# A change to a kernel

A Trainium2 kernel in Tile. Each change is traced through the code before it is run; then its result is given, and at the end why.

## The inputs

From the reference program:

~~~python
D_MODEL = 1024
BATCH = 1
SEQ = 1024
DEPTH = 1
N_META = 16
BLOCK = 128
WINDOW = 128
HEAD_DIM = 64
A_HEADS = D_MODEL // 256
A_V_DIM = 2 * HEAD_DIM
A_WIDTH = A_HEADS * A_V_DIM
B_HEADS = D_MODEL // 128
B_KV_HEADS = max(1, B_HEADS // 4)
B_GROUP = B_HEADS // B_KV_HEADS
B_WIDTH = B_HEADS * HEAD_DIM
D_FF = -(-8 * D_MODEL // (3 * 256)) * 256
EPS = 1e-6
QA_W = A_HEADS * 2 * HEAD_DIM
KA_W = A_HEADS * 2 * HEAD_DIM
VA_W = A_WIDTH
QB_W = B_WIDTH
KB_W = B_KV_HEADS * HEAD_DIM
VB_W = B_KV_HEADS * HEAD_DIM
GATE_W = D_MODEL
PROJ_W = QA_W + KA_W + VA_W + QB_W + KB_W + VB_W + 2 * GATE_W
kernel_name = "hybrid_diffattn_swa_gated_encoder"
_drawn_inputs = setup_inputs
def setup_inputs(seed: int = 0) -> dict:
    key = jax.random.key(seed)
    ks = jax.random.split(key, 20)
    def w(k, shape, fan_in):
        return jax.random.normal(k, shape, jnp.float32) * (fan_in ** -0.5)
    def gain(k, shape):
        return 1.0 + 0.02 * jax.random.normal(k, shape, jnp.float32)
    return {
        "x": jax.random.normal(ks[0], (BATCH, SEQ, D_MODEL), jnp.float32),
        "meta_tokens": jax.random.normal(ks[1], (N_META, D_MODEL), jnp.float32),
        "norm_mix": gain(ks[2], (DEPTH, D_MODEL)),
        "w_in": w(ks[3], (DEPTH, D_MODEL, PROJ_W), D_MODEL),
        "lambda_q1": 0.1 * jax.random.normal(ks[4], (DEPTH, HEAD_DIM), jnp.float32),
        "lambda_k1": 0.1 * jax.random.normal(ks[5], (DEPTH, HEAD_DIM), jnp.float32),
        "lambda_q2": 0.1 * jax.random.normal(ks[6], (DEPTH, HEAD_DIM), jnp.float32),
        "lambda_k2": 0.1 * jax.random.normal(ks[7], (DEPTH, HEAD_DIM), jnp.float32),
        "subln_gain": gain(ks[8], (DEPTH, A_V_DIM)),
        "sink_logits": 0.5 * jax.random.normal(ks[9], (DEPTH, B_HEADS), jnp.float32),
        "w_branch_a": w(ks[10], (DEPTH, A_WIDTH, D_MODEL), A_WIDTH),
        "w_branch_b": w(ks[11], (DEPTH, B_WIDTH, D_MODEL), B_WIDTH),
        "w_out": w(ks[12], (DEPTH, D_MODEL, D_MODEL), D_MODEL),
        "norm_ffn": gain(ks[13], (DEPTH, D_MODEL)),
        "w_ff_gate": w(ks[14], (DEPTH, D_MODEL, D_FF), D_MODEL),
        "w_ff_up": w(ks[15], (DEPTH, D_MODEL, D_FF), D_MODEL),
        "w_ff_down": w(ks[16], (DEPTH, D_FF, D_MODEL), D_FF),
        "norm_final": gain(ks[17], (D_MODEL,)),
    }
def setup_inputs(seed=0):
    import zlib
    import numpy as np
    out = dict(_drawn_inputs(seed))
    spreads = {}
    factors = {'norm_mix': 3.231,
     'lambda_k1': 3.904,
     'lambda_q2': 4.143,
     'subln_gain': 6.242,
     'sink_logits': 64.0,
     'norm_ffn': 3.974,
     'norm_final': 8.264}
    for name, (base, spread) in spreads.items():
        noise = np.random.default_rng([zlib.crc32(name.encode()), seed]).standard_normal(out[name].shape)
        drawn = base * np.exp(spread * noise) if base else spread * noise
        out[name] = __import__('jax').numpy.asarray(drawn.astype(out[name].dtype))
    for name, factor in factors.items():
        out[name] = (out[name] * factor).astype(out[name].dtype)
    return out
~~~

## The kernel

This version passes the check below.

~~~python
from contextlib import ExitStack
from itertools import chain
import concourse.bass as bass
import concourse.tile as tile
from concourse import mybir
from concourse.masks import make_identity
from concourse._compat import with_exitstack
F32 = mybir.dt.float32
F32R = mybir.dt.float32r
I32 = mybir.dt.int32
AF = mybir.ActivationFunctionType
ALU = mybir.AluOpType
AX = mybir.AxisListType
PSUM = bass.MemoryType.PSUM
DRAM = bass.MemoryType.DRAM
P = 128
S = 1024
D = 1024
NM = 16
L = S + NM
DC = D // P
NT = S // P
HD = 64
AH = 4
BH = 8
BG = 2
FF = 2816
NF = FF // P
EPS = 1e-6
LAMBDA_INIT = 0.2
FAR = 1e32
SC = 5
N_WAIT = 3
PP2 = 2
COMBINE_POOL = (0, 1, 2, 3)
SLOTS = "sgsgsngsgsgstntnt"
S_BUFS = (3, 2)
AT_BUFS = 2
G_BUFS = 2
HOLD = 36
GT_BUFS = 4
WB_BUFS = 3
RAW_BUFS = 2
G_HEAD = 6
G_FIRST = 18
QK_BUFS = 3
W_BUFS = 2
X_BUFS = 2
T_LAG = 2
V_AT = 2
O_POOL = (0, 2, 4)
LAG = 2
E_STEPS = 1
GROUP = 2
SCHED = dict(schedule_with_timeline_sim=True)
C_QA, C_KA, C_VA, C_QB, C_KB, C_VB, C_GA, C_GB = 0, 512, 1024, 1536, 2048, 2176, 2304, 3328
@with_exitstack
def encoder_block(ctx: ExitStack, tc: tile.TileContext, x, meta, norm_mix, w_in, lq1, lk1, lq2, lk2,
                  subln, sink, w_ba, w_bb, w_o, norm_ffn, w_g, w_u, w_d, norm_final, out, dbg=None):
    nc = tc.nc
    x = x[0]
    out = out[0]
    w_in, w_ba, w_bb, w_o = w_in[0], w_ba[0], w_bb[0], w_o[0]
    w_g, w_u, w_d = w_g[0], w_u[0], w_d[0]
    def f32(ap):
        return ap.bitcast(F32)
    def pool(name, side="left", space=None, bufs=1):
        kw = {} if space is None else {"space": space}
        if space is not DRAM:
            kw["reuse_waits"] = "tile"
        cm = tc.tile_pool(name=name, bufs=bufs, side=side, **kw)
        p = cm.__enter__()
        return p, lambda: cm.__exit__(None, None, None)
    const, close_const = pool("const")
    small, close_small = pool("small", bufs=4)
    dram, close_dram = pool("dram", space=DRAM)
    def bank(p, tag, name, bufs):
        return p.tile([P, 512], F32, tag=tag, name=name, bufs=bufs)
    qa_d = [dram.tile([2, P, S], F32, name=f"qa_d{h}") for h in range(AH)]
    ka_d = [dram.tile([2, P, L], F32, name=f"ka_d{h}") for h in range(AH)]
    va_d = [dram.tile([P, 2, 9, P], F32, name=f"va_d{h}") for h in range(AH)]
    g_d = [dram.tile([P, S], F32, name=f"g_d{i}") for i in range(16)]
    ya_d = [dram.tile([P, S], F32, name=f"ya_d{h}") for h in range(4)]
    yb_d = [dram.tile([P, S], F32, name=f"yb_d{h}") for h in range(4)]
    ident = const.tile([P, P], F32, name="ident")
    make_identity(nc, ident)
    ones = const.tile([P, 1], F32, name="ones")
    nc.gpsimd.memset(ones, 1.0)
    neg_half = const.tile([P, 4], F32, name="neg_half")
    nc.gpsimd.memset(neg_half, -0.5)
    def split(hi, lo, src, lo_eng):
        nc.scalar.activation(hi, src, AF.Copy)
        lo_eng.tensor_tensor(lo, src, f32(hi), ALU.subtract)
    def rstd_of(ss, n, parts, name):
        r = small.tile([P, 1], F32, tag="rstd", name=name)
        nc.gpsimd.tensor_scalar(r[:parts], ss, 1.0 / n, EPS, ALU.mult, ALU.add)
        nc.gpsimd.tensor_tensor(r[:parts], r[:parts], neg_half[:parts, 0:1], ALU.pow)
        return r
    def row(p, src, n, name):
        t = p.tile([P, n], F32, name=name, bufs=1)
        nc.sync.dma_start(t, src.broadcast_to([P, n]))
        return t
    def normed(p, src, parts, gain, name, tag="xn", bufs=2, on_pool=False):
        xn = p.tile([P, D], F32, tag=tag, name=f"xn_{name}", bufs=bufs)
        ss = small.tile([P, 1], F32, tag="ss", name=f"ss_{name}")
        nc.scalar.activation(xn[:parts], src, AF.Square, accum_out=ss[:parts])
        r = rstd_of(ss[:parts], D, parts, f"rstd_{name}")
        if on_pool:
            nc.gpsimd.tensor_scalar(xn[:parts], src, r[:parts], 1.0, ALU.mult, ALU.mult)
            nc.gpsimd.tensor_tensor(xn[:parts], xn[:parts], gain[:parts], ALU.mult)
        else:
            nc.vector.scalar_tensor_tensor(xn[:parts], src, r[:parts], gain[:parts], ALU.mult, ALU.mult)
        return xn
    def transposed(pp, xn, parts, hi, lo, at, name):
        for b in range(2):
            pt = pp(f"ptn_{name}_{b}").rearrange("p (c t) -> p c t", c=4)
            for c in range(4):
                k = 4 * b + c
                nc.tensor.transpose(pt[:, c, :parts], xn[:parts, k * P:(k + 1) * P], ident[:parts, :parts])
            h = hi[:, 4 * b:4 * b + 4, at:at + parts]
            nc.scalar.activation(h, pt[:, :, :parts], AF.Copy)
            nc.vector.tensor_tensor(lo[:, 4 * b:4 * b + 4, at:at + parts], pt[:, :, :parts], f32(h), ALU.subtract)
    acon, close_acon = pool("acon", "right")
    hpool, close_hpool = pool("hpool", "right")
    wpool, close_wpool = pool("wpool", "right")
    stage, close_stage = pool("stage", "right")
    psum2 = None
    psum1, close_psum1 = pool("psum1", space=PSUM)
    def pp_bank(name):
        return bank(psum1, "pp", name, 3 if psum1 is not psum2 else PP2)
    hT_hi = hpool.tile([P, DC, L], F32R, name="hT_hi")
    hT_lo = hpool.tile([P, DC, L], F32R, name="hT_lo")
    Q_CHUNKS = [(0, 512), (512, 512)]
    A_CHUNKS = [(0, 352), (352, 352), (704, 336)]
    KB_CHUNKS = [(0, 256), (256, 256), (512, 256), (768, 272)]
    QB_CHUNKS = [(0, 256), (256, 256), (512, 256), (768, 256)]
    K_CHUNKS = [(0, 384), (384, 384), (768, 272)]
    queue = []
    def prep(col, name, p=None):
        w = wpool.tile([P, DC, P], F32, tag="w", name=f"w_{name}", bufs=2)
        nc.sync.dma_start(w, w_in[:, col:col + P].rearrange("(c p) n -> p c n", p=P))
        p, bufs = (p, 1) if p else (wpool, W_BUFS)
        wh = p.tile([P, DC, P], F32R, tag="wh", name=f"wh_{name}", bufs=bufs)
        wl = p.tile([P, DC, P], F32R, tag="wl", name=f"wl_{name}", bufs=bufs)
        split(wh, wl, w, nc.gpsimd)
        return wh, wl
    order = [C_KB, C_QB, C_VB]
    for h in range(AH):
        order += [C_QA + h * P, C_VA + h * P, C_KA + h * P]
        if h == 1:
            order += [C_QB + 2 * P, C_QB + 3 * P]
    order += [C_GB + i * P for i in range(8)] + [C_GA + i * P for i in range(8)]
    prepped = {}
    def ensure(n):
        while order and len(prepped) < n:
            col = order.pop(0)
            prepped[col] = prep(col, f"c{col}")
    turning_v = []
    def project_steps(col, chunks, name, evac):
        wh, wl = prepped.pop(col)
        terms = [(wh, hT_hi), (wh, hT_lo), (wl, hT_hi)]
        for at, n in chunks:
            ps = pp_bank(f"pp_{name}_{at}")
            for c in range(DC):
                for i, (a, b) in enumerate(terms):
                    nc.tensor.matmul(ps[:, :n], a[:, c, :], b[:, c, at:at + n],
                                     start=(c == 0 and i == 0), stop=(c == DC - 1 and i == 2))
                if c == DC - 1:
                    evac(ps[:, :n], at, n)
                yield
    def project(col, chunks, name, evac):
        ensure(1)
        for i, _ in enumerate(project_steps(col, chunks, name, evac)):
            if i % DC == V_AT and turning_v:
                next(turning_v[0], None)
        ensure(W_BUFS - 1)
    def evac_split(scale, consume):
        def run(ps, at, n):
            st = stage.tile([P, 2, 512], F32R, tag="qk", name="qk_stage", bufs=QK_BUFS)
            hi, lo = st[:, 0, :n], st[:, 1, :n]
            if scale is None:
                nc.scalar.activation(hi, ps, AF.Copy)
                nc.vector.tensor_tensor(lo, ps, f32(hi), ALU.subtract)
            else:
                nc.scalar.activation(hi, ps, AF.Copy, scale=scale)
                nc.vector.scalar_tensor_tensor(lo, ps, scale, f32(hi), ALU.mult, ALU.subtract)
            consume(f32(st), at, n)
        return run
    def project_v(col, name, evac):
        vt = bpool.tile([P, L + NM], F32, tag="vt", name=f"vt_{name}", bufs=1)
        project(col, K_CHUNKS, name, lambda ps, at, n: nc.scalar.copy(vt[:, at:at + n], ps))
        nc.vector.tensor_copy(vt[:, L:L + NM], vt[:, S:L])
        def turn():
            for b in range(3):
                nb = 4 if b < 2 else 1
                kp = P if b < 2 else 2 * NM
                pt = pp_bank(f"pv_{name}_{b}").rearrange("p (c t) -> p c t", c=4)
                for i in range(nb):
                    k = 4 * b + i
                    nc.tensor.transpose(pt[:kp, i, :], vt[:, k * P:k * P + kp], ident)
                evac(pt[:kp, :nb, :], 4 * b, nb, kp)
                yield
        turning_v[:] = [turn()]
    def flush_v():
        for g in turning_v:
            for _ in g:
                pass
    bpool, close_bpool = pool("bpool")
    kb = [bpool.tile([P, 2, NT, 144], F32R, name=f"kb{g}") for g in range(BG)]
    vb = [bpool.tile([P, 9, P], F32R, name=f"vb{g}") for g in range(BG)]
    def kb_consume(st, at, n):
        b0, nb = at // P, n // P
        for g in range(BG):
            rows = slice(64 * g, 64 * g + 64)
            for hl in range(2):
                for var, dst in ((0, slice(64 * hl, 64 * hl + 64)), (1, slice(64 - 64 * hl, 128 - 64 * hl))):
                    nc.sync.dma_start(f32(kb[g])[dst, var, b0:b0 + nb, 0:P],
                                      st[rows, hl, :nb * P].rearrange("p (b k) -> p b k", k=P))
                    if n % P:
                        nc.sync.dma_start(f32(kb[g])[dst, var, :, P:144],
                                          st[rows, hl, nb * P:n].unsqueeze(1).broadcast_to([64, NT, NM]))
    def vb_evac(pt, k0, nb, kp):
        for g in range(BG):
            src = pt[:, :, 64 * g:64 * g + 64]
            hi = vb[g][:kp, k0:k0 + nb, 0:64]
            lo = vb[g][:kp, k0:k0 + nb, 64:128]
            nc.scalar.activation(hi, src, AF.Copy)
            nc.vector.tensor_tensor(lo, src, f32(hi), ALU.subtract)
    def new_qb(g):
        return bpool.tile([P, 4, S], F32R, tag="qb", name=f"qb{g}", bufs=1)
    def qb_steps(g, qb, jj):
        j = 2 * g + jj
        def consume(st, at, n):
            for par in range(2):
                for hl in range(2):
                    nc.sync.dma_start(f32(qb)[64 * hl:64 * hl + 64, 2 * jj + par, at:at + n],
                                      st[64 * par:64 * par + 64, hl, :n])
        return project_steps(C_QB + j * P, QB_CHUNKS if j < 2 else Q_CHUNKS, f"qb{j}", evac_split(qbs[:, j:j + 1], consume))
    def project_qb(g, qb):
        for jj in range(2):
            ensure(1)
            for _ in qb_steps(g, qb, jj):
                pass
            ensure(W_BUFS - 1)
    def attend_b(g, t, qb):
        nm = f"{g}_{t}"
        b0, b1 = max(t - 1, 0), min(t + 2, NT)
        nb = b1 - b0
        W = nb * 144
        j0 = b0 - t + 1
        tb = tbx[:, j0:j0 + nb, :].rearrange("p j k -> p (j k)")
        st = bpool.tile([P, 4, 432], F32, tag="bs", name=f"bs_{nm}", bufs=2)
        mn = small.tile([P, 4], F32, tag="bmn", name=f"bmn_{nm}")
        dn = small.tile([P, 4], F32, tag="bdn", name=f"bdn_{nm}")
        es = small.tile([P, 4], F32, tag="bes", name=f"bes_{nm}")
        hs = slice(4 * g, 4 * g + 4)
        for r in range(4):
            ps = bank(psum1, "bs", f"bps_{nm}_{r}", 2)
            for v in range(2):
                nc.tensor.matmul(ps[:, :W], qb[:, r, t * P:(t + 1) * P],
                                 kb[g][:, v, b0:b1, :].rearrange("p b k -> p (b k)"), start=(v == 0), stop=(v == 1))
            nc.vector.tensor_tensor_reduce(st[:, r, :W], ps[:, :W], tb, 2.0 ** -(4 * g + r + 1), nsink[:, 4 * g + r:4 * g + r + 1],
                                           ALU.add, ALU.min, mn[:, r:r + 1])
        nc.vector.tensor_tensor(es, mn, sinkb[:, hs], ALU.add)
        for r in range(4):
            nc.scalar.activation(st[:, r, :W], st[:, r, :W], AF.Exp, bias=mn[:, r:r + 1], scale=-1.0,
                                 accum_out=dn[:, r:r + 1])
        nc.scalar.activation(es, es, AF.Exp)
        nc.vector.tensor_tensor(dn, dn, es, ALU.add)
        nc.vector.reciprocal(dn, dn)
        for r in range(4):
            nc.gpsimd.tensor_scalar(st[:, r, :W], st[:, r, :W], dn[:, r:r + 1], 1.0, ALU.mult, ALU.mult)
        md = bpool.tile([P, 4, 2 * NM], F32, tag="bmd", name=f"bmd_{nm}", bufs=2)
        own = (t - b0) * 144 + P
        nc.gpsimd.tensor_copy(md.rearrange("p r (a k) -> p r a k", a=2),
                              st[:, :, own:own + NM].unsqueeze(2).broadcast_to([P, 4, 2, NM]))
        def finish():
            py = bank(psum1, "by", f"bpy_{nm}", 1)
            blocks = [(k, P, (k - b0) * 144) for k in range(b0, b1)] + [(8, 2 * NM, (t - b0) * 144 + P)]
            for k, kp, o in blocks:
                pt = bank(psum1, "bt", f"bpt_{nm}_{k}", 2).rearrange("p (r t) -> p r t", r=4)
                for r in range(4):
                    nc.tensor.transpose(pt[:kp, r, :], st[:, r, o:o + P] if k < 8 else md[:, r], ident)
                tr = bpool.tile([P, 2, 4, P], F32R, tag="btr", name=f"btr_{nm}_{k}", bufs=4)
                nc.scalar.activation(tr[:kp, 0], pt[:kp], AF.Copy)
                lo = tr[:, 1] if k < 8 else tr[:NM, 0]
                nc.vector.tensor_tensor(lo, pt[:lo.shape[0]], f32(tr[:lo.shape[0], 0]), ALU.subtract)
                for hl in range(2 if k < 8 else 1):
                    nc.tensor.matmul(py, vb[g][:kp, k, :], tr[:kp, hl].rearrange("p r t -> p (r t)"),
                                     start=(k == b0 and hl == 0), stop=(k == 8))
            y1 = bpool.tile([64, 512], F32, tag="by1", name=f"by1_{nm}", bufs=2)
            nc.scalar.copy(y1, py[64:128])
            nc.vector.tensor_tensor(y1, py[0:64], y1, ALU.add)
            for jj in range(2):
                for par in range(2):
                    r = 2 * jj + par
                    nc.sync.dma_start(yb_d[2 * g + jj][64 * par:64 * par + 64, t * P:(t + 1) * P],
                                      y1[:, r * P:(r + 1) * P])
        return finish
    qb = new_qb(0)
    qbs = acon.tile([P, 4], F32, name="qbs")
    for j in range(4):
        nc.gpsimd.memset(qbs[0:64, j:j + 1], -(2.0 ** (2 * j - 2)))
        nc.gpsimd.memset(qbs[64:128, j:j + 1], -(2.0 ** (2 * j - 1)))
    gmix = bpool.tile([P, D], F32, tag="bys", name="gmix", bufs=1)
    xts, xns, done, early = {}, {}, [], []
    def load_x(t):
        xts[t] = bpool.tile([P, D], F32, tag="btr", name=f"x_{t}", bufs=4)
        if t < NT:
            nc.sync.dma_start(xts[t], x[t * P:(t + 1) * P, :])
        else:
            nc.sync.dma_start(xts[t][:NM], meta)
    def norm_x(t):
        parts = P if t < NT else NM
        i = len(done)
        done.append(t)
        tag, bufs = ("vt", 1) if i % 3 == 2 else ("bs", 2)
        xns[t] = normed(bpool, xts.pop(t)[:parts], parts, gmix, f"a{t}", tag=tag, bufs=bufs)
    def turn_x(t):
        parts = P if t < NT else NM
        transposed(lambda name: bank(psum1, "bt", name, 2), xns.pop(t), parts, hT_hi, hT_lo, t * P, f"a{t}")
    def advance(n):
        while n > 0 and early:
            g, left = early[0]
            next(g)
            n -= 1
            if left == 1:
                early.pop(0)
            else:
                early[0] = (g, left - 1)
    load_x(0)
    nc.sync.dma_start(gmix, norm_mix.broadcast_to([P, D]))
    load_x(1)
    ensure(1)
    norm_x(0)
    load_x(2)
    norm_x(1)
    turn_x(0)
    ensure(2)
    load_x(3)
    norm_x(2)
    turn_x(1)
    p_kb = project_steps(C_KB, KB_CHUNKS, "kb", evac_split(None, kb_consume))
    p_q0 = qb_steps(0, qb, 0)
    p_q1 = qb_steps(0, qb, 1)
    prepped[C_QB + P] = prep(C_QB + P, "qbx", bpool)
    early += [(p_kb, DC), (p_q0, DC), (p_q1, DC)]
    advance(E_STEPS)
    load_x(NT)
    norm_x(3)
    turn_x(2)
    advance(E_STEPS)
    load_x(4)
    norm_x(4)
    turn_x(3)
    early += [(p_kb, DC), (p_q0, DC), (p_q1, DC)]
    advance(E_STEPS)
    load_x(5)
    norm_x(NT)
    norm_x(5)
    turn_x(4)
    advance(E_STEPS)
    load_x(6)
    norm_x(6)
    turn_x(NT)
    turn_x(5)
    early += [(p_kb, DC), (p_q0, DC), (p_q1, DC)]
    advance(E_STEPS)
    load_x(7)
    norm_x(7)
    turn_x(6)
    advance(E_STEPS)
    turn_x(7)
    early += [(p_kb, DC), (p_q0, DC), (p_q1, DC)]
    advance(100)
    dist = acon.tile([P, 1920], F32, name="dist")
    tbx = acon.tile([P, 3, 144], F32, name="tbx")
    for i in range(2):
        cols = slice(960 * i, 960 * i + 960)
        it = bpool.tile([P, 960], I32, tag="btr", name=f"it{i}", bufs=4)
        nc.gpsimd.iota(it, [[-1, 960]], base=896 - 960 * i, channel_multiplier=1)
        nc.vector.tensor_copy(dist[:, cols], it)
        neg = bpool.tile([P, 960], F32, tag="btr", name=f"neg{i}", bufs=4)
        nc.vector.tensor_scalar(neg, dist[:, cols], -1.0, None, ALU.mult)
        nc.vector.tensor_tensor(dist[:, cols], dist[:, cols], neg, ALU.max)
    far = bpool.tile([P, 384], F32, tag="btr", name="far", bufs=4)
    win = dist[:, 768:1152]
    nc.vector.tensor_scalar(far, win, 128.5, FAR, ALU.is_gt, ALU.mult)
    nc.vector.tensor_tensor(tbx[:, :, 0:P], win.rearrange("p (j k) -> p j k", j=3),
                            far.rearrange("p (j k) -> p j k", j=3), ALU.max)
    for j in range(3):
        nc.gpsimd.memset(tbx[:, j, P:144], 0.0 if j == 1 else FAR)
    no_dist = acon.tile([P, NM], F32, name="no_dist")
    nc.gpsimd.memset(no_dist, 0.0)
    far_a = acon.tile([P, 1], F32, name="far_a")
    nc.gpsimd.memset(far_a, 3e38)
    gsub = acon.tile([P, 1], F32, name="gsub")
    nc.sync.dma_start(gsub, subln.rearrange("o p -> p o"), allow_slow_non_contiguous=True)
    nc.vector.tensor_scalar(gsub, gsub, 1.0 - LAMBDA_INIT, None, ALU.mult)
    sinkb = acon.tile([P, BH], F32, name="sinkb")
    nc.sync.dma_start(sinkb, sink.broadcast_to([P, BH]))
    nsink = acon.tile([P, BH], F32, name="nsink")
    nc.vector.tensor_scalar(nsink, sinkb, -1.0, None, ALU.mult)
    neglam = acon.tile([P, 1], F32, name="neglam")
    lam_in = bpool.tile([P, 4, HD], F32, tag="by1", name="lam_in", bufs=2)
    for i, v in enumerate((lq1, lk1, lq2, lk2)):
        nc.sync.dma_start(lam_in[:, i, :], v.broadcast_to([P, HD]))
    lam_p = bpool.tile([P, 2, HD], F32, tag="bys", name="lam_p", bufs=1)
    nc.vector.tensor_tensor(lam_p, lam_in[:, 0::2, :], lam_in[:, 1::2, :], ALU.mult)
    lam_s = acon.tile([P, 2], F32, name="lam_s")
    nc.vector.tensor_reduce(lam_s, lam_p, AX.X, ALU.add)
    nc.scalar.activation(lam_s, lam_s, AF.Exp)
    nc.vector.tensor_scalar(neglam, lam_s[:, 1:2], lam_s[:, 0:1], LAMBDA_INIT, ALU.subtract, ALU.subtract)
    project_v(C_VB, "vb", vb_evac)
    flush_v()
    def project_a(h):
        def q_consume(st, at, n):
            for m in range(2):
                nc.sync.dma_start(qa_d[h][m, :, at:at + n].rearrange("(a d) t -> d a t", a=2),
                                  st[64 * m:64 * m + 64, :, :n])
        def k_consume(st, at, n):
            for m in range(2):
                nc.sync.dma_start(ka_d[h][m, :, at:at + n].rearrange("(a d) t -> d a t", a=2),
                                  st[64 * m:64 * m + 64, :, :n])
        def va_evac(pt, k0, nb, kp):
            vs = stage.tile([P, 2, 4, P], F32R, tag="qk", name="va_stage", bufs=QK_BUFS)
            hi, lo = vs[:kp, 0, :nb, :], vs[:kp, 1, :nb, :]
            nc.scalar.activation(hi, pt, AF.Copy)
            nc.vector.tensor_tensor(lo, pt, f32(hi), ALU.subtract)
            nc.sync.dma_start(va_d[h][:kp, :, k0:k0 + nb, :], f32(vs)[:kp, :, :nb, :])
        project(C_QA + h * P, Q_CHUNKS, f"qa{h}", evac_split(-(2.0 ** (2 * h - 1)), q_consume))
        project_v(C_VA + h * P, f"va{h}", va_evac)
        project(C_KA + h * P, K_CHUNKS, f"ka{h}", evac_split(None, k_consume))
    def units_b(g, qb):
        pending = None
        for t in range(NT):
            nxt = attend_b(g, t, qb)
            if pending:
                pending()
            pending = nxt
        pending()
    units_b(0, qb)
    project_a(0)
    project_a(1)
    qb = new_qb(1)
    project_qb(1, qb)
    units_b(1, qb)
    project_a(2)
    project_a(3)
    flush_v()
    close_bpool()
    close_psum1()
    def branch_w(p, o, src, nme):
        w = p.tile([P, 4, P], F32, tag="w", name=f"wbr{nme}_{o}", bufs=2)
        nc.sync.dma_start(w, src[:, o * P:(o + 1) * P].rearrange("(c p) n -> p c n", p=P))
        wh = p.tile([P, 2, 4, P], F32R, tag="wh", name=f"wbh{nme}_{o}", bufs=WB_BUFS)
        split(wh[:, 0], wh[:, 1], w, nc.gpsimd)
        return wh
    def branch_mm(ps, w, src, tk):
        for j in range(4):
            for n, (a, b) in enumerate(((0, 0), (0, 1), (1, 0))):
                nc.tensor.matmul(ps, w[:, a, j, :], src[j][:, b, tk],
                                 start=(j == 0 and n == 0), stop=(j == 3 and n == 2))
    def gate_steps():
        for i in range(16):
            def g_evac(ps, at, n, i=i):
                st = gstage.tile([P, 512], F32, tag="g", name="gate_stage", bufs=G_BUFS)
                nc.scalar.copy(st, ps)
                nc.sync.dma_start(g_d[i][:, at:at + n], st)
            ensure(1)
            col = (C_GB if i < 8 else C_GA) + (i % 8) * P
            for _ in project_steps(col, Q_CHUNKS, f"g{i}", g_evac):
                yield
            ensure(W_BUFS - 1)
    close_stage()
    gstage, close_stage = pool("gstage", "right")
    apool, close_apool = pool("apool")
    psum2, close_psum2 = pool("psum2", space=PSUM)
    psum1 = psum2
    def load_a(h):
        p = apool
        qs, ks = [None, None], [None, None]
        for m in (1, 0):
            q = qs[m] = p.tile([P, S], F32R, tag=f"q{m}", name=f"aq{h}_{m}")
            k = ks[m] = p.tile([P, 2, L], F32R, tag=f"k{m}", name=f"ak{h}_{m}")
            nc.sync.dma_start(f32(q), qa_d[h][m])
            nc.sync.dma_start(f32(k)[:, 0, :], ka_d[h][m])
            for hl in range(2):
                nc.sync.dma_start(f32(k)[64 - 64 * hl:128 - 64 * hl, 1, :], ka_d[h][m, 64 * hl:64 * hl + 64, :])
        v = p.tile([P, 2, 9, P], F32R, tag="v", name=f"av{h}")
        nc.sync.dma_start(f32(v)[:, :, 0:8, :], va_d[h][:, :, 0:8, :])
        nc.sync.dma_start(f32(v)[:2 * NM, 0, 8, :], va_d[h][:2 * NM, 0, 8, :])
        nc.sync.dma_start(f32(v)[2 * NM:3 * NM, 0, 8, :], va_d[h][:NM, 1, 8, :])
        return qs, ks, v
    def scores_a(h, t, ld, s):
        slope = 2.0 ** -(2 * (h + 1))
        qs, ks, _ = ld
        nm = f"{h}_{t}"
        mn = small.tile([P, 2, 4], F32, tag="amn", name=f"amn_{nm}")
        dn = small.tile([P, 2], F32, tag="adn", name=f"adn_{nm}")
        u0 = 896 - t * P
        for m in (1, 0):
            s[m] = apool.tile([P, L + 2 * NM], F32, tag=f"s{m}", name=f"as{m}_{nm}", bufs=S_BUFS[m])
            low = far_a
            for i, (k0, n) in enumerate(A_CHUNKS):
                ps = bank(psum2, "sc", f"aps_{nm}_{m}_{k0}", SC)
                for vv in range(2):
                    nc.tensor.matmul(ps[:, :n], qs[m][:, t * P:(t + 1) * P], ks[m][:, vv, k0:k0 + n],
                                     start=(vv == 0), stop=(vv == 1))
                parts = [(k0, min(k0 + n, S), dist[:, u0 + k0:u0 + min(k0 + n, S)])]
                if k0 + n > S:
                    parts.insert(0, (S, L, no_dist))
                for j, (a, b, far_by) in enumerate(parts):
                    nc.vector.tensor_tensor_reduce(s[m][:, a:b], ps[:, a - k0:b - k0], far_by, slope, low,
                                                   ALU.add, ALU.min, mn[:, m, i + j:i + j + 1])
                    low = mn[:, m, i + j:i + j + 1]
                if i < 2:
                    yield
            nc.scalar.activation(s[m][:, 0:L], s[m][:, 0:L], AF.Exp, bias=low, scale=-1.0, accum_out=dn[:, m:m + 1])
            nc.vector.reciprocal(dn[:, m:m + 1], dn[:, m:m + 1])
            if m:
                (nc.gpsimd if t % 4 in COMBINE_POOL else nc.vector).tensor_scalar(
                    s[1][:, 0:L], s[1][:, 0:L], dn[:, 1:2], neglam, ALU.mult, ALU.mult)
            yield
        nc.vector.scalar_tensor_tensor(s[0][:, 0:L], s[0][:, 0:L], dn[:, 0:1], s[1][:, 0:L], ALU.mult, ALU.add)
        nc.gpsimd.tensor_copy(s[0][:, L:L + 2 * NM].rearrange("p (a k) -> p a k", a=2),
                              s[0][:, S:L].unsqueeze(1).broadcast_to([P, 2, NM]))
    def transpose_a(h, t, s, at_):
        i = t % 2
        for b in range(3):
            nb = 4 if b < 2 else 1
            kp = P if b < 2 else 3 * NM
            pt = bank(psum2, "sc", f"apt_{h}_{t}_{b}", SC).rearrange("p (k t) -> p k t", k=4)
            for j in range(nb):
                k = 4 * b + j
                nc.tensor.transpose(pt[:kp, j, :], s[:, k * P:k * P + kp], ident)
            hi = at_[:kp, 4 * b:4 * b + nb, 0, i * P:(i + 1) * P]
            lo = at_[:, 4 * b:4 * b + nb, 1, i * P:(i + 1) * P] if b < 2 else hi[:NM]
            nc.scalar.activation(hi, pt[:kp, :nb], AF.Copy)
            nc.vector.tensor_tensor(lo, pt[:lo.shape[0], :nb], f32(hi)[:lo.shape[0]], ALU.subtract)
            yield
    def values_a(h, t, v, at_, py):
        cols = slice(t % 4 // 2 * 256, t % 4 // 2 * 256 + 256)
        for part in range(3):
            for k in range(3 * part, 3 * part + 3):
                kp = P if k < 8 else 3 * NM
                for j, (a, b) in enumerate(((0, 0), (0, 1), (1, 0)) if k < 8 else ((0, 0),)):
                    nc.tensor.matmul(py[:, cols], v[:kp, a, k, :], at_[:kp, k, b, :],
                                     start=(k == 0 and j == 0), stop=(k == 8))
            yield
    def normed_a(h, c, py):
        nm = f"{h}_{c}"
        ysq = apool.tile([P, 512], F32, tag="ysq", name=f"ysq_{nm}", bufs=1)
        nc.scalar.activation(ysq, py, AF.Square)
        yg = apool.tile([P, 512], F32, tag="yg", name=f"yg_{nm}", bufs=2)
        nc.scalar.activation(yg, py, AF.Copy, scale=gsub)
        yield
        pst = bank(psum2, "sc", f"apst_{nm}", SC)
        for i in range(4):
            nc.tensor.matmul(pst[:, i:i + 1], ysq[:, i * P:(i + 1) * P], ones, start=True, stop=True)
        f = small.tile([P, 4], F32, tag="af", name=f"af_{nm}", bufs=2)
        nc.vector.tensor_scalar(f, pst[:, 0:4], 1.0 / P, EPS, ALU.mult, ALU.add)
        nc.gpsimd.tensor_tensor(f, f, neg_half, ALU.pow)
        for _ in range(N_WAIT):
            yield
        pf = bank(psum2, "sc", f"apf_{nm}", SC)
        for i in range(4):
            nc.tensor.transpose(pf[:, i * P:(i + 1) * P], f[:, i:i + 1].broadcast_to([P, P]), ident)
        nc.vector.tensor_tensor(yg, yg, pf, ALU.mult)
        nc.sync.dma_start(ya_d[h][:, c * 512:c * 512 + 512], yg)
        yield
    gates = gate_steps()
    n_gates = [256 - HOLD]
    def fill(n):
        while n > 0 and n_gates[0] > 0:
            n, n_gates[0] = n - 1, n_gates[0] - 1
            next(gates, None)
    acc = [None]
    def turn(done):
        h, t, s, at_, v = done
        yield from transpose_a(h, t, s[0], at_)
    def later(done):
        h, t, s, at_, v = done
        if t % 4 == 1:
            acc[0] = bank(psum2, "acc", f"apy_{h}_{t}", 1)
        yield from values_a(h, t, v, at_, acc[0])
        if t % 4 == 3:
            yield from normed_a(h, t // 4, acc[0])
    order_pe = tc.manual_schedule(engines={mybir.EngineType.PE})
    order_pe.__enter__()
    tiles, turning, tail = [], iter(()), []
    def step_tail():
        while tail and next(tail[0], True):
            tail.pop(0)
    for n in range(AH * NT + T_LAG):
        scoring, turning = iter(()), iter(())
        if n < AH * NT:
            h, t = divmod(n, NT)
            if t == 0:
                ld = load_a(h)
                fill(G_HEAD if h else G_FIRST)
            if t % 2 == 0:
                at_ = apool.tile([P, 9, 2, 256], F32R, tag="at", name=f"at{h}_{t}", bufs=AT_BUFS)
            s = [None, None]
            tiles.append((h, t, s, at_, ld[2]))
            scoring = scores_a(h, t, ld, s)
        if n >= T_LAG:
            turning = turn(tiles[n - T_LAG])
        for what in SLOTS:
            if what == "s":
                next(scoring, None)
            elif what == "t":
                next(turning, None)
            elif what == "n":
                step_tail()
            else:
                fill(1)
        next(scoring, None)
        if n >= T_LAG and tiles[n - T_LAG][1] % 2:
            tail.append(later(tiles[n - T_LAG]))
    n_gates[0] += HOLD
    while tail:
        step_tail()
        fill(4)
    order_pe.__exit__(None, None, None)
    close_apool()
    fill(1000)
    ypool, close_ypool = pool("ypool")
    close_psum2()
    close_stage()
    close_wpool()
    close_hpool()
    close_acon()
    psum3, close_psum3 = pool("psum3", space=PSUM)
    def ps_bank(name):
        return bank(psum3, "bank", name, 8)
    ring, close_ring = pool("ring", "right")
    opool, close_opool = pool("opool", "right")
    def ring_tile(name):
        return ring.tile([P, 2, 2, DC, P], F32R, tag="w", name=name, bufs=2)
    wohs = [ring_tile(f"woh_{q}") for q in range(2)]
    tb = ypool.tile([P, DC, S], F32, name="tb")
    ybpool, close_yb = pool("ybpool")
    first_w = [branch_w(ypool, o, w_bb, "b") for o in range(2)]
    def load_y(p, src, nme):
        ys = []
        for j in range(4):
            raw = ypool.tile([P, S], F32, tag="raw", name=f"raw_{nme}{j}", bufs=RAW_BUFS)
            nc.sync.dma_start(raw, src[j])
            ys.append(p.tile([P, 2, S], F32R, name=f"{nme}{j}"))
            split(ys[j][:, 0], ys[j][:, 1], raw, nc.vector)
        return ys
    yb = load_y(ybpool, yb_d, "yb")
    def gated(i, o, half, w, src):
        tk = slice(half * 512, half * 512 + 512)
        gt = ypool.tile([P, 512], F32, tag="gt", name=f"gt_{i}_{o}_{half}", bufs=GT_BUFS)
        nc.sync.dma_start(gt, g_d[8 * i + o][:, tk])
        nc.scalar.activation(gt, gt, AF.Sigmoid)
        ps = ps_bank(f"ppa_{o}_{half}_{i}")
        branch_mm(ps, w, src, tk)
        return gt, ps, tk
    for o in range(DC):
        w = first_w[o] if o < 2 else branch_w(ypool, o, w_bb, "b")
        for half in range(2):
            gt, ps, tk = gated(0, o, half, w, yb)
            nc.vector.tensor_tensor(tb[:, o, tk], gt, ps, ALU.mult)
    close_yb()
    yapool, close_ya = pool("yapool")
    ya = load_y(yapool, ya_d, "ya")
    mpool, close_mpool = pool("mpool", "right")
    mT = mpool.tile([P, DC, 2, S], F32R, name="mT")
    for o in range(DC):
        w = branch_w(ypool, o, w_ba, "a")
        for half in range(2):
            gt, ps, tk = gated(1, o, half, w, ya)
            nc.vector.tensor_tensor(gt, gt, ps, ALU.mult)
            nc.gpsimd.tensor_tensor(gt, gt, tb[:, o, tk], ALU.add)
            split(mT[:, o, 0, tk], mT[:, o, 1, tk], gt, nc.vector)
    wos = []
    def prep_wo(q):
        cols = slice(q * 256, q * 256 + 256)
        wh = (wohs[q] if q < 2 else ring_tile(f"woh_{q}")).rearrange("p a b c n -> p a (b c n)").rearrange("p a (c n) -> p a c n", n=256)
        for c in range(0, DC, 4):
            w = ring.tile([P, 4, 256], F32, tag="xn", name=f"wo_{q}_{c}", bufs=X_BUFS)
            nc.sync.dma_start(w, w_o[c * P:(c + 4) * P, cols].rearrange("(c p) n -> p c n", p=P))
            split(wh[:, 0, c:c + 4], wh[:, 1, c:c + 4], w, nc.gpsimd)
        wos.append(wh)
    prep_wo(0)
    prep_wo(1)
    close_ya()
    close_ypool()
    h2pool, close_h2 = pool("h2pool")
    h2 = h2pool.tile([P, NT, D], F32, name="h2")
    for t in range(NT):
        nc.sync.dma_start(h2[:, t, :], x[t * P:(t + 1) * P, :])
    hnpool, close_hn = pool("hnpool")
    hn_hi = hnpool.tile([P, DC, S], F32R, name="hn_hi")
    hn_lo = hnpool.tile([P, DC, S], F32R, name="hn_lo")
    gffn = row(opool, norm_ffn, D, "gffn")
    def out_proj(t, q):
        ps = ps_bank(f"po_{q}_{t}")
        cols = slice(q * 256, q * 256 + 256)
        tk = slice(t * P, (t + 1) * P)
        for c in range(DC):
            for n, (a, b) in enumerate(((0, 0), (0, 1), (1, 0))):
                nc.tensor.matmul(ps[:, :256], mT[:, c, a, tk], wos[q][:, b, c, :],
                                 start=(c == 0 and n == 0), stop=(c == DC - 1 and n == 2))
        nc.vector.tensor_tensor(h2[:, t, cols], h2[:, t, cols], ps[:, :256], ALU.add)
    for t in range(NT):
        out_proj(t, 0)
    prep_wo(2)
    for t in range(NT):
        out_proj(t, 1)
    prep_wo(3)
    for t in range(NT):
        out_proj(t, 2)
    def prep_ff(f):
        wh = ring_tile(f"wff_{f}")
        for i, src in enumerate((w_g, w_u)):
            w = ring.tile([P, DC, P], F32, tag="xn", name=f"wf{i}_{f}", bufs=X_BUFS)
            nc.sync.dma_start(w, src[:, f * P:(f + 1) * P].rearrange("(c p) n -> p c n", p=P))
            split(wh[:, i, 0], wh[:, i, 1], w, nc.gpsimd)
        return wh
    ahead = prep_ff(0)
    xns = {}
    def turn_f(t):
        transposed(ps_bank, xns.pop(t), P, hn_hi, hn_lo, t * P, f"f{t}")
    order_pe = tc.manual_schedule(engines={mybir.EngineType.PE})
    order_pe.__enter__()
    for t in range(NT):
        out_proj(t, 3)
        if t >= LAG:
            turn_f(t - LAG)
        xns[t] = normed(ring, h2[:, t, :], P, gffn, f"f{t}", bufs=X_BUFS)
    close_mpool()
    close_opool()
    gpool, close_gpool = pool("gpool", "right")
    def prep_down(f):
        wd = gpool.tile([P, D], F32, tag="wd", name=f"wd_{f}", bufs=2)
        nc.sync.dma_start(wd, w_d[f * P:(f + 1) * P, :])
        wdh = gpool.tile([P, 2, D], F32R, tag="wdh", name=f"wdh_{f}", bufs=GROUP + 1)
        split(wdh[:, 0], wdh[:, 1], wd, nc.gpsimd)
        return wdh
    def gate_up(f, ws, act):
        for half in range(2):
            tk = slice(half * 512, half * 512 + 512)
            pgu = [ps_bank(f"pgu_{f}_{half}_{i}") for i in range(2)]
            for i in range(2):
                for c in range(DC):
                    for n, (a, b) in enumerate(((0, hn_hi), (0, hn_lo), (1, hn_hi))):
                        nc.tensor.matmul(pgu[i], ws[:, i, a, c, :], b[:, c, tk],
                                         start=(c == 0 and n == 0), stop=(c == DC - 1 and n == 2))
                if i == 0:
                    yield
            sg = gpool.tile([P, 512], F32, tag="sg", name=f"sg_{f}_{half}", bufs=2)
            nc.scalar.activation(sg, pgu[0], AF.Silu)
            nc.vector.tensor_tensor(sg, sg, pgu[1], ALU.mult)
            split(act[:, 0, tk], act[:, 1, tk], sg, nc.vector)
            yield
    def down(g0, acts, wds, t, after=None):
        tk = slice(t * P, (t + 1) * P)
        last = len(acts) - 1
        for half in range(2):
            cols = slice(half * 512, half * 512 + 512)
            ps = ps_bank(f"pd_{g0}_{t}_{half}")
            for i, (act, wdh) in enumerate(zip(acts, wds)):
                for n, (a, b) in enumerate(((0, 0), (0, 1), (1, 0))):
                    nc.tensor.matmul(ps, act[:, a, tk], wdh[:, b, cols],
                                     start=(i == 0 and n == 0), stop=(i == last and n == 2))
            nc.vector.tensor_tensor(h2[:, t, cols], h2[:, t, cols], ps, ALU.add)
            if after:
                after(half, cols)
    def finish(t):
        p, tag, bufs = (gpool, "wd", 2) if t % 2 else (ring, "xn", X_BUFS)
        o = p.tile([P, D], F32, tag=tag, name=f"o_{t}", bufs=bufs)
        ss = small.tile([P, 2], F32, tag="ss2", name=f"ss_o{t}")
        def square(half, cols):
            nc.scalar.activation(o[:, cols], h2[:, t, cols], AF.Square, accum_out=ss[:, half:half + 1])
        down(g0, acts, wds, t, square)
        r = small.tile([P, 1], F32, tag="rstd", name=f"rstd_o{t}")
        nc.vector.tensor_tensor(r, ss[:, 0:1], ss[:, 1:2], ALU.add)
        nc.vector.tensor_scalar(r, r, 1.0 / D, EPS, ALU.mult, ALU.add)
        nc.gpsimd.tensor_tensor(r, r, neg_half[:, 0:1], ALU.pow)
        if t < NT - 1:
            if t in O_POOL:
                nc.scalar.activation(o, h2[:, t, :], AF.Copy, scale=r)
                nc.gpsimd.tensor_tensor(o, o, nfin, ALU.mult)
            else:
                nc.vector.scalar_tensor_tensor(o, h2[:, t, :], r, nfin, ALU.mult, ALU.mult)
            nc.sync.dma_start(out[t * P:(t + 1) * P, :], o)
        else:
            for i in range(2):
                cols = slice(i * 512, i * 512 + 512)
                nc.vector.scalar_tensor_tensor(o[:, cols], h2[:, t, cols], r, nfin[:, cols], ALU.mult, ALU.mult)
                nc.sync.dma_start(out[t * P:(t + 1) * P, cols], o[:, cols])
    acts, wds, g0 = [], [], 0
    late = list(range(NT - LAG, NT))
    for f in range(NF):
        ws, ahead = ahead, None
        wds.append(prep_down(f))
        acts.append(gpool.tile([P, 2, S], F32R, tag="act", name=f"act_{f}", bufs=GROUP + 1))
        for _ in gate_up(f, ws, acts[-1]):
            if late:
                turn_f(late.pop(0))
        if f == 0:
            order_pe.__exit__(None, None, None)
        if f + 1 < NF:
            ahead = prep_ff(f + 1)
        if len(acts) < GROUP and f + 1 < NF:
            continue
        if f + 1 == NF:
            nfin = row(gpool, norm_final.rearrange("(o n) -> o n", o=1), D, "nfin")
        for t in range(NT):
            if f + 1 < NF:
                down(g0, acts, wds, t)
            else:
                finish(t)
        acts, wds, g0 = [], [], f + 1
    for close in (close_gpool, close_ring, close_hn, close_h2, close_psum3, close_dram, close_small, close_const):
        close()
_INS = ['x', 'meta_tokens', 'norm_mix', 'w_in', 'lambda_q1', 'lambda_k1', 'lambda_q2', 'lambda_k2',
        'subln_gain', 'sink_logits', 'w_branch_a', 'w_branch_b', 'w_out', 'norm_ffn', 'w_ff_gate',
        'w_ff_up', 'w_ff_down', 'norm_final']
_OUTS = [((1, 1024, 1024), 'float32')]
def kernel(**inputs):
    import numpy as _np
    import concourse.bacc as _bacc
    import concourse.tile as _tile
    from concourse import mybir as _mybir
    from concourse.bass_utils import run_bass_kernel_spmd as _run
    nc = _bacc.Bacc("TRN2", target_bir_lowering=False, num_devices=1)
    arrays, args = {}, []
    for name in _INS:
        a = _np.ascontiguousarray(inputs[name])
        arrays[f"in_{name}_dram"] = a
        args.append(nc.dram_tensor(f"in_{name}_dram", a.shape, _mybir.dt.from_np(a.dtype), kind="ExternalInput").ap())
    for i, (shape, dtype) in enumerate(_OUTS):
        dt = _mybir.dt.from_np(_np.dtype(dtype))
        args.append(nc.dram_tensor(f"out_{i}_dram", shape, dt, kind="ExternalOutput").ap())
    with _tile.TileContext(nc, **SCHED) as tc:
        encoder_block(tc, *args)
    r = _run(nc, [arrays], core_ids=[0])
    got = tuple(r.results[0][f"out_{i}_dram"] for i in range(len(_OUTS)))
    return got[0]
~~~

## The check

Each version is built for the chip and then run in the instruction-level simulator with its race detector on. The run must end, and the outputs must be finite and agree with the reference within bounds. A version can fail by a data race, a semaphore race, a deadlock, NaN or inf, wrong values, a read of memory that it has not written, or a refusal by the build. The simulator fills memory that was never written with NaN and refuses most reads of bytes that still belong to an earlier tile. Tile gives a tile its slot at its first write; tiles of one tag take their slots in the order in which the code first writes them, while other ready work may be reordered; a deadlock over slots is found when the kernel is built.

## Change 1, to the kernel above

~~~diff
--- before.py
+++ after.py
@@ -33,8 +33,8 @@
 N_WAIT = 3
 PP2 = 2
 COMBINE_POOL = (0, 1, 2, 3)
-SLOTS = "sgsgsngsgsgstntnt"
-S_BUFS = (3, 2)
+SLOTS = "tgsgsngstgsgsntnt"
+S_BUFS = (4, 2)
 AT_BUFS = 2
 G_BUFS = 2
 HOLD = 36
~~~

### Trace

1. The hunk holds two edits.
 - `SLOTS` goes from "sgsgsngsgsgstntnt" to "tgsgsngstgsgsntnt". It sets the order in which each trip of the attention-A loop steps `scoring`, `turning`, `tail` and `fill`, touching PSUM tags `sc`, `acc`, `pp` and SBUF tags `s0`, `s1`, `at`.
 - `S_BUFS` goes from (3, 2) to (4, 2). It is used as `bufs=S_BUFS[m]`, so tag `s0` gets a fourth slot and `s1` keeps two.

2. Space for the fourth `s0` slot: `[P, L + 2 * NM]` in F32 is 1072 × 4 = 4288 bytes.
 - `apool`: q 8192, k 16640, v 9216, s0 4 × 4288 = 17152, s1 8576, at 36864, ysq 2048, yg 4096; total 102784.
 - Right side: hpool 66560, wpool 24576, gstage 4096, acon about 9696.
 - const and small are about 1728 with padding.
 - The sum is about 209440. The Trainium skill's SBUF page leaves about 208 KiB, 212992 bytes, after the descriptor scratch.
 - The earlier `bpool` phase already needs more: 95872 for bpool, 12288 for stage, and the same const, small, acon, hpool and wpool, about 210720.
 The new phase stays below that figure, so space closes.

3. Letter counts, old string: s 6, g 5, n 3, t 3. New string, by position: t1 g2 s3 g4 s5 n6 g7 s8 t9 g10 s11 g12 s13 n14 t15 n16 t17. That gives s 5, g 5, n 3, t 4. One `s` has become a `t`. Gate filling and tail stepping per trip keep their counts.

4. The extra `t`: `transpose_a` yields once per `b in range(3)`, so t1, t9 and t15 issue all three blocks, and t17 meets `next(turning, None)` on a generator that then ends. Harmless in itself.

5. Does the lost `s` leave work unissued? `scores_a` yields, for each m in (1, 0), after chunk 0, after chunk 1 (`if i < 2: yield`) and once after the exponential. That is 6 yields, and code follows the last one, so 7 resumptions are needed. The old trip gave 6 from the string plus the closing `next(scoring, None)`: 7. The new trip gives 5 + 1 = 6.

6. By hand for n = 0 (h=0, t=0):
 - s3: m=1 chunk 0.
 - s5: m=1 chunk 1.
 - s8: m=1 chunk 2, Exp, reciprocal, scaling of `s[1]` by `neglam`.
 - s11: m=0 chunk 0.
 - s13: m=0 chunk 1.
 - closing next: m=0 chunk 2, Exp into `s[0][:, 0:L]`, reciprocal, and a stop at the sixth yield.
 The two instructions behind it are never issued: the `scalar_tensor_tensor` that adds `s[1]` into `s[0]`, and `nc.gpsimd.tensor_copy(s[0][:, L:L + 2 * NM]...)`.

7. Could a later trip resume it? Trip 1 opens with `scoring, turning = iter(()), iter(())` and rebinds `scoring` to a new generator. `tiles` stores `(h, t, s, at_, ld[2])`, not the generator. The drain loop steps only `tail` and `fill`. So the remainder is lost for n = 0, a middle n such as 17, and n = 31 alike.

8. Who then writes columns 1040 to 1071 of `s[0]`? The score reductions write `s[m][:, a:b]` with b at most L = 1040, and Exp writes `0:L`. The dropped copy is the only writer of the rest.

9. Who reads them? At n = 2, `turn(tiles[0])` runs `transpose_a`, and its block b = 2 has kp = 3 * NM = 48 and k = 8: `nc.tensor.transpose(pt[:kp, j, :], s[:, k * P:k * P + kp], ident)` reads columns 1024 to 1071. The last 32 have no writer in this tile. The slot is either untouched memory or bytes of an earlier pool's tile; both are unwritten or stale for this tile. That read is certain on every schedule.

10. Remaining places. Slot order: `at` has two slots. The pair transposed in trips 2p+2 and 2p+3 is queued for values at the end of 2p+3; four trips offer 12 `n` steps for 3 + 8 steps of work, so pairs clear before `at` is reused even with the transpose moved to the front. Slots of `s0` are freed by transposes two trips later, with four available. No cycle over slots appears. The missing combine would also give wrong attention values, since `s[0]` stays an unnormalised exponential without the second map, but only beyond the bad read.

11. Weighing: space and slots close. Two faults come from the lost resumption: the unwritten 32 columns, read by the first b = 2 transpose at n = 2, and the missing combine. The read is met first, before any output can be compared, and NaN would only be its consequence. The forecast is a refused read of unwritten or stale memory in the transpose of `s[:, 1024:1072]`.

Verdict before the run: it reads memory that it has not written, or goes out of bounds (chance of passing: 2 in 100).

### Result

The version produced NaN or inf.

~~~text
NonfiniteError: apt_0_1_2_3761 has 4096 nan elements, 66.66666666666666%
~~~

## Trying a fix

Steps 5, 6, 8 and 9 already found this fault. In `apt_0_1_2` the name gives h = 0, t = 1, b = 2; 48 × 128 = 6144 elements, and 4096 are the 32 rows from the unwritten columns. `SLOTS` must supply a sixth `s`; the surplus fourth `t` makes room.

~~~diff
--- before.py
+++ after.py
@@ -34,5 +34,5 @@
 PP2 = 2
 COMBINE_POOL = (0, 1, 2, 3)
-SLOTS = "tgsgsngstgsgsntnt"
+SLOTS = "tgsgsngstgsgsnsnt"
 S_BUFS = (4, 2)
 AT_BUFS = 2
~~~

Six `s` and the closing call make seven resumptions, so the combine and the copy into columns 1040 to 1071 are issued each trip. Three `t` at positions 1, 9 and 17 still cover three blocks; five `g` and three `n` stay. Space already closed at build. Values of an `at` pair are issued before its slot is reused, and `s0` frees two trips ahead. The remaining risk is a slot cycle through the five `sc` banks, which looks small. Chance of passing: 93 in 100.

The patched version passed the check.

The run confirms that a sixth `s` in `SLOTS` ends the NaN, and that `s0` with four slots and the leading `t` also pass; the patched version was not run on a chip. The patch cures the fault and adds no ordering beyond the string's. It gives up only the early third `t`, which moves from position 15 to 17. Draining `scoring` after the string, where one `next(scoring, None)` stands, would mend it too.

## Why change 1 failed

The rule is that of a Python generator: code behind a `yield` runs only on one more resumption. `scores_a` has six yields with instructions behind the last, so `SLOTS` and the closing `next(scoring, None)` together owe seven. Before the change six `s` and that one call supplied exactly this, with none to spare.

A chip would be harmed: by the code, the two attention maps are never combined and 32 of the last block's 48 columns are leftover bytes.

The trace in hindsight. The cause was reached, by steps 5 to 9, with step 5 deciding: "The new trip gives 5 + 1 = 6" against seven needed.

Step 11 is false in "a refused read of unwritten or stale memory": no refusal came; the read went through and NaN was reported in the PSUM tile `apt_0_1_2`. Step 9's read at n = 2 does take place, but the tile reported is the next one: with `T_LAG` 2, t = 1 is turned at n = 3. Whether the t = 0 block held finite bytes is open; likely its slot held finite leftovers, and step 9 left "untouched memory or bytes of an earlier pool's tile" undecided.

Step 10's second fault, the missing combine, is absent from the patched version, whose closing call reaches both instructions. Step 2's conclusion that space closes and step 10's that no slot cycle appears hold: the patched version keeps the four `s0` slots and the leading `t`, and it was built and passed.

To carry over. When a change edits a string that steps a generator, count its resumptions against the yields plus the code after the last one, and name which later read needs each instruction that is left unissued.
